# A change to a kernel

A Trainium2 kernel in raw Bass. Each change is traced through the code before it is run; then its result is given, and at the end why.

## The inputs

From the reference program:

~~~python
D_MODEL = 1024
BATCH = 1
SEQ = 256
DEPTH = 2
CHUNK = 64
EPS = 1e-6
ROPE_BASE = 10000.0
RET_HEADS = 4
RET_DIM = 128
RET_VDIM = 128
ATT_HEADS = 8
ATT_DIM = 64
ATT_LEFT_CHUNKS = 8
REL_CLIP = 128
REL_SIZE = CHUNK - 1 + REL_CLIP + 1
SB_HEADS = 16
SB_DIM = 64
SB_BLOCK = 128
N_EXPERTS = 16
N_GROUPS = 4
TOP_K = 2
D_EXPERT = 512
N_EVEN = (DEPTH + 1) // 2
N_ODD = DEPTH // 2
RET_W = RET_HEADS * RET_DIM
RET_VW = RET_HEADS * RET_VDIM
ATT_W = ATT_HEADS * ATT_DIM
EVEN_IN = 2 * RET_W + 2 * RET_VW + 3 * ATT_W
EVEN_MIX = RET_VW + ATT_W
EVEN_SPLITS = (RET_W, 2 * RET_W, 2 * RET_W + RET_VW, 2 * RET_W + 2 * RET_VW,
               2 * RET_W + 2 * RET_VW + ATT_W, 2 * RET_W + 2 * RET_VW + 2 * ATT_W)
SB_W = SB_HEADS * SB_DIM
ODD_IN = 3 * SB_W
HEAD_DIM = 64
N_A_LAYERS = DEPTH // 2
N_B_LAYERS = DEPTH - N_A_LAYERS
MEM_LEN = 256
MEM_HEADS = 4
MEM_W = MEM_HEADS * HEAD_DIM
RWKV_HEADS = (D_MODEL - MEM_W) // HEAD_DIM
RWKV_W = RWKV_HEADS * HEAD_DIM
BLOCK = 128
def setup_inputs(seed=0):
    out = dict(first_inputs(seed))
    for name, value in second_inputs(seed + 1).items():
        if name != "x":
            out[name + "_2"] = value
    return out
def setup_inputs(seed=0):
    import zlib
    import numpy as np
    out = dict(_drawn_inputs(seed))
    spreads = {}
    factors = {'att_q_norm_g': 8.0,
     'att_k_norm_g': 3.64,
     'ffn_pre_norm_2': 4.765,
     'mix_norm_2': 3.517,
     'ffn_post_norm_2': 5.769,
     'mem_norm_2': 8.0,
     'mem_q_norm_2': 8.0,
     'mem_k_norm_2': 8.0,
     'a_w_up_2': 5.368,
     'a_a0_2': 3.176,
     'a_kk_scale_2': 64.0,
     'a_k_a_2': 6.016,
     'a_lnx_g_2': 52.633,
     'a_lnx_b_2': 64.0,
     'b_q_norm_2': 8.0,
     'kv_norm_2': 22.355,
     'kv_k_norm_2': 21.697,
     'rel_bias_2': 17.36}
    for name, (base, spread) in spreads.items():
        noise = np.random.default_rng([zlib.crc32(name.encode()), seed]).standard_normal(out[name].shape)
        drawn = base * np.exp(spread * noise) if base else spread * noise
        out[name] = __import__('jax').numpy.asarray(drawn.astype(out[name].dtype))
    for name, factor in factors.items():
        out[name] = (out[name] * factor).astype(out[name].dtype)
    return out
~~~

## The kernel

This version passes the check below. Parts that the changes do not touch are left out, as marked.

~~~python
import math
from contextlib import ExitStack
import numpy as np
import concourse.bass as bass
from concourse import mybir
F32 = mybir.dt.float32
F32R = mybir.dt.float32r
I32 = mybir.dt.int32
ALU = mybir.AluOpType
ACT = mybir.ActivationFunctionType
AX = mybir.AxisListType
NRAW = 7
NSPLIT = 3
BIG = 1e30
HA, HC = 0.5, 0.5
# ... lines 16 to 21 stand in the diff
    for x in ap.shape[1:]:
        n *= x
    return n
class Gauge:
# ... lines 26 to 39 left out
    def activation(self, out, src, *args, **kw):
        return self.some(count(src))
    def tensor_reduce(self, out, src, *args, **kw):
        return self.some(count(src))
    def tensor_tensor(self, out, *args, **kw):
        return self.some(count(out))
    def tensor_scalar(self, out, *args, **kw):
        return self.some(count(out), 0.5)
# ... lines 48 to 81 left out
    def do(self, fn, *after, back=False):
        u = self.under
        self.counts[u] = n = self.counts.get(u, 0) + 1
        if self.when is not None:
            self.when[self.name + u, n] = t = self.estimate(fn, after)
            if not back:
                self.latest = max(self.latest, t)
        if not back and not u:
            self.front = n
        self.ops.append(("op", (self.name + u, fn), flat(after)))
        return (self.name + u, n)
# ... lines 93 to 119 left out
    for kind, what, toks in ops:
# ... lines 121 to 152 left out
    got, left = [None] * len(gens), list(enumerate(gens))
# ... lines 154 to 162 left out
def weave(K, *streams):
    gens = [s[0] for s in streams]
    got = [None] * len(gens)
    left = list(range(len(gens)))
    ready = [0.0] * len(gens)
    idle = set()
    def steps():
        return sum(len(l.ops) for l in K.lanes)
    while left:
        if K.dry:
            if all(i in idle for i in left):
                idle.clear()
            i = min((i for i in left if i not in idle), key=lambda i: ready[i] + streams[i][2])
            K.order.append(i)
        else:
            i = K.order.pop(0)
        n = steps()
        for l in K.lanes:
            l.latest = 0.0
        K.rot = streams[i][1]
        try:
            hint = next(gens[i])
        except StopIteration as end:
            got[i], hint = end.value, None
            left.remove(i)
        if steps() > n:
            ready[i] = max(l.latest for l in K.lanes)
            idle.clear()
        elif hint is None:
            idle.add(i)
        if hint:
            ready[i] = max(ready[i], hint)
    return got
def bc(ap, axis, n):
    a = ap.unsqueeze(axis)
    shape = list(a.shape)
    shape[axis] = n
    return a.broadcast_to(shape)
# ... lines 201 to 218 left out
NCON = _cons()
# ... lines 220 to 223 left out
        self.K = srcs[0].shape[0] // 128
# ... lines 225 to 228 left out
        self.ready = []
# ... lines 230 to 243 left out
        self.turn = list(range(n))
# ... lines 245 to 247 left out
    def claim(self, turn=None):
        turn = self.turn if turn is None else turn
        i = next(i for i in turn if i not in self.held)
        turn.remove(i)
        turn.append(i)
        self.held.add(i)
        return i
class Guess:
    def __init__(self, K):
        self.K = K
# ... lines 258 to 273 left out
        c.split = split
        c.due = self.K.pe.when.get(("due", 2 * c.n), self.came[c.n] + (1.0 if split else 0.0))
    def cut(self, early=False):
        K = self.K
# ... lines 278 to 286 left out
        K.act.us = max(K.act.us, self.came[k]) + 0.1 + n / 1200
        K.lows.us = max(K.lows.us, K.act.us + 0.14) + 0.1 + n / (960 if K.lows is K.dve else 450)
        K.act.when["due", 2 * k + i] = self.free[k] = K.lows.us
    def ok(self, c, need):
        if not c.split:
            self.K.act.when["due", 2 * c.n] = self.came[c.n]
            return [("due", 2 * c.n)]
        while ("due", 2 * c.n + need) not in self.K.act.when:
            self.cut()
        return [("due", 2 * c.n + need)]
# ... lines 297 to 299 left out
class Core:
# ... lines 301 to 305 left out
        self.lanes = (self.pe, self.act, self.dve, self.pool, self.sp)
# ... lines 307 to 325 left out
        self.bfree = Places(8)
        self.rot = [4, 5, 6, 7]
        self.smfree = Places(4)
        self.tf = {"f": [], "h": [], "l": []}
    def ps(self, b):
        return self.m["ps"][:, 512 * b:512 * b + 512]
    def con(self, name):
        a, n = CONS[name]
        return self.m["con"][:, a:a + n]
    def col(self, name, i=0, n=1):
        a, _ = COLS[name]
# ... lines 337 to 339 left out
    def bank(self):
        return self.bfree.claim(self.rot)
# ... lines 342 to 358 left out
    def ok(self, c, k=None, part=0):
        need = 1 if k is None else 2 * (part * c.one + k * c.N) // c.size
        if self.dry:
            return self.guess.ok(c, need)
        if not self.plan[c.n][1]:
            return [c.came]
        while len(c.ready) <= need:
            self.cut_piece()
        return c.ready[0:need + 1]
# ... lines 368 to 389 left out
        for i, (slot, tok) in enumerate(self.slots):
# ... lines 391 to 398 left out
        toks = [t for s, t in self.slots if s in slots]
        assert len(toks) == len(slots), (self.slots, slots)
        return toks
    def give_back(self, tok, slots=None):
# ... lines 403 to 414 left out
        assert not self.pieces and all(c is None or c.over for c in self.last_of)
# ... lines 416 to 431 left out
    def pump(self):
        go = not self.dry
        while go:
            go = False
            n = self.issued
            got = self.slot_for(n) if n < len(self.plan) else None
            if got:
                slot, free = got
                srcs, split, _ = self.plan[n]
# ... lines 441 to 466 left out
    ada = None
    def mm(self, seq, *after):
        def fn(e):
            for o, l, r, a, b in seq:
                i = e.matmul(o, l, r, start=a, stop=b)
            return i
        self.mms += 1
        if self.pieces and self.mms - self.pieces[0][0].since >= LAG:
            self.cut_piece()
        if self.dry:
            self.guess.cut(early=True)
        return self.pe.do(fn, *after)
    def tp(self, seq, *after):
        eye = self.con("eye")
        def fn(e):
            for o, i in seq:
                p = i.shape[0]
                x = e.transpose(o, i, eye[0:p, 0:p])
            return x
        return self.pe.do(fn, *after)
    def rsqrt(self, src, scale, eps, *after, slot=None):
        n = src.shape[-1]
        self.smslot = self.smfree.claim() if slot is None else slot
        at = 128 * self.smslot
        sm = self.m["sm"]
        v, y, a, b = (sm[:, at + i * 32:at + i * 32 + n] for i in range(4))
        d = self.dve
        free = self.smfree[at // 128]
        t = d.do(lambda e: e.tensor_scalar(v, src, scale, eps, ALU.mult, ALU.add), after, free)
        t = d.do(lambda e: e.tensor_scalar(y.bitcast(I32), v.bitcast(I32), -0.5, 1597463007.0, ALU.mult, ALU.add), t)
        for _ in range(3):
            t = d.do(lambda e: e.scalar_tensor_tensor(a, y, -0.5, y, ALU.mult, ALU.mult), t)
            t = d.do(lambda e: e.tensor_tensor(b, a, v, ALU.mult), t)
            t = d.do(lambda e: e.scalar_tensor_tensor(y, b, 1.5, y, ALU.add, ALU.mult), t)
        return y, t
    def rsqrt_pool(self, src, scale, low, *after, slot=None):
        n = src.shape[-1]
        self.smslot = self.smfree.claim() if slot is None else slot
# ... lines 505 to 509 left out
        first = t
        p = self.pool
        t = p.do(lambda e: e.tensor_scalar(y.bitcast(I32), v.bitcast(I32), -0.5, 1597463007.0, ALU.mult, ALU.add), t)
        for _ in range(3):
# ... lines 514 to 517 left out
        return y, t, first
    def row_stats(self, x, xtok, junk, jfree, pool=False):
        slot = self.smfree.claim()
        ss = self.m["ss"][:, slot * 2:slot * 2 + 2]
        ts = None
        for b in range(2):
            ts = self.act.do(lambda e, b=b: e.activation(junk, x[:, b, :], ACT.Square, accum_out=ss[:, b:b + 1]),
                             xtok[b], jfree, self.smfree[slot], ts)
# ... lines 526 to 531 stand in the diff
        m = self.m
        hf, hh, hl = (m[n][:, :].rearrange("p (k n) -> p k n", k=8) for n in ("htf", "hth", "htl"))
        plain, halves = [], []
        parts = len(xtok[0])
        def turn(kp):
            b = self.bank()
            p = self.ps(b)
            i = kp * 2 * parts // nk
            return b, self.tp([(p[:, j * 256 + tb * 128:j * 256 + tb * 128 + 128],
                                x[:, tb, (2 * kp + j) * 128:(2 * kp + j) * 128 + 128]) for j in range(2) for tb in range(2)],
                              xtok[0][i], xtok[1][i], self.bfree[b], self.ready)
        turned = {}
        if early:
# ... lines 545 to 547 left out
            scale, shift, tok = scale()
        for kp in range(nk // 2):
# ... lines 550 to 583 left out
def ffn(K, norm, w_in, w_out, early=None):
    m = K.m
    X = m["x"]
    F = w_in.shape[1] // 2
    S = F // 256
    fence = K.quiet = K.fence()
    K.rot = [4, 5, 6, 7]
    junk = K.ar(0, 1024)
    diag = K.ar(1024, 256)
    R = K.ar(1280, 256)
    G = [K.ar(1536 + 512 * i, 512) for i in range(2)]
    V = [K.ar(2560 + 512 * i, 512) for i in range(2)]
    AH = [m["ah"][:, 512 * i:512 * i + 512] for i in range(2)]
    AL = [m["al"][:, 512 * i:512 * i + 512] for i in range(2)]
    _, ht = K.make_ht(X, K.xtok, norm)
    st = {}
    def stats():
# ... lines 601 to 604 left out
        th = K.dve.do(lambda e: e.tensor_scalar(st["half"], r, 0.5, None, ALU.mult), t, fence)
        K.smfree[K.smslot] = [th]
# ... lines 607 to 610 left out
        t = K.mm([(K.ps(b)[:, 128 * i:128 * i + 128], K.con("ones"), diag[:, 128 * i:128 * i + 128], i == 0, i == 1)
                  for i in range(2)], ds, K.bfree[b])
        st["R"] = K.act.do(lambda e: e.activation(R, K.ps(b)[:, 0:256], ACT.Copy), t, fence)
        K.bfree[b] = [st["R"]]
# ... lines 615 to 630 left out
    for s in range(S + 1):
# ... lines 632 to 635 left out
        if s < S:
# ... lines 637 to 652 left out
            th = K.act.do(lambda e, i=i: e.activation(AH[i], G[i], ACT.Copy), t, afree[i])
# ... lines 654 to 676 left out
    for half in range(2):
        for tb in range(2):
            xs = X[:, tb, 512 * half:512 * half + 512]
            b = tb * 2 + half
            t = K.dve.do(lambda e, xs=xs, b=b, tb=tb: e.scalar_tensor_tensor(xs, K.ps(b), st["half"][:, tb:tb + 1], xs, ALU.mult, ALU.add),
                         last[tb, half], st["th"])
            K.bfree[b] = [t]
            K.xtok[tb][half] = [t]
class Ada:
    def __init__(self, K, bank):
        self.K, self.bank = K, bank
        self.todo = [(l, g, k) for l in range(2) for g in range(3) for k in range(8)]
        self.got = {}
# ... lines 690 to 692 left out
        self.ca = K.dve.do(lambda e: e.tensor_copy(ca[:, :].rearrange("p (k r) -> p k r", r=32), bc(m["ss"][:, 8:16], 2, 32)), t)
        self.free = None
    def step(self, n=1):
        K = self.K
        m = K.m
        for _ in range(n):
            if not self.todo:
                return
            l, g, k = self.todo.pop(0)
            c = K.take(K.t["ada_w"][l][128 * k:128 * k + 128, 2048 * g:2048 * g + 2048], False)
            p = K.ps(self.bank)
            seq = [(p[32 * j:32 * j + 32, :], m["ca"][:, 32 * k:32 * k + 32], c.raw(0, 512 * j, 512 * j + 512), k == 0, k == 7)
                   for j in range(4)]
            t = K.mm(seq, K.ok(c), self.ca, K.bfree[self.bank])
            K.done(c, t)
            if k == 7:
                self.close(l, g, t)
    def close(self, l, g, t):
        K = self.K
# ... lines 712 to 718 left out
        src = p.rearrange("p (c j r) -> p j c r", c=4, j=4)[:, :, :, 0:1].rearrange("p j c r -> p j (c r)")
        t = K.dve.do(lambda e: e.tensor_tensor(m["mod"][:, at:at + 16].rearrange("p (j c) -> p j c", j=4), src,
                                               K.col("adb", at, 16).rearrange("p (j c) -> p j c", j=4), ALU.add), t, K.ready)
        K.bfree[self.bank] = [t]
        self.got[l, g] = t
# ... lines 724 to 728 left out
    def affine(self, l, which):
        K = self.K
        sh, t1 = self.cols(l, 3 * which)
        sc, t2 = self.cols(l, 3 * which + 1)
# ... lines 733 to 735 left out
        return out, sh, [t, t1]
    def gate(self, l, which, diag, free, banks):
        K = self.K
        g, t = self.cols(l, 3 * which + 2)
        t = K.dve.do(lambda e: e.tensor_tensor(diag.rearrange("p (k n) -> p k n", k=8), bc(K.con("eye"), 1, 8), bc(g, 2, 128), ALU.mult),
                     t, free)
        toks = []
        for h in range(2):
            b = banks[h]
            q = K.mm([(K.ps(b), K.con("ones"), diag[:, 512 * h:512 * h + 512], True, True)], t, K.bfree[b])
            q = K.act.do(lambda e, h=h, b=b: e.activation(K.m["gb"][:, 512 * h:512 * h + 512], K.ps(b), ACT.Copy), q, K.gbfree)
            K.bfree[b] = [q]
            toks.append(q)
# ... lines 749 to 759 stand in the diff
    b = [K.bank(), K.bank()]
    rows = src.shape[0] // 128
    step = 4 if n > 256 else 8
    t = None
    for c in range(rows // step):
        w = K.take(src[128 * step * c:128 * step * (c + 1), c0:c0 + n], True)
        yield w.due
        for k4 in range(step):
            k = step * c + k4
            seq = []
            for tb in range(2):
                seq += three(K.ps(b[tb])[:, 0:n], K.hi(k, 128 * tb, 128 * tb + 128), K.lo(k, 128 * tb, 128 * tb + 128),
                             w.hi(k4, 0, n), w.lo(k4, 0, n), k == 0, k == rows - 1)
# ... lines 773 to 776 left out
class Product:
    def __init__(self, K, src, ht, hi=None, lo=None):
        self.K, self.src, self.ht = K, src, ht
        self.hi, self.lo = hi or K.hi, lo or K.lo
        self.parts = src.shape[0] // 256
        self.toks = {}
        self.begun = 0
    def part(self, c):
        K, ht = self.K, self.ht
        w = K.take(self.src[256 * c:256 * c + 256, :], True)
        yield w.due
        first, last = self.begun == 0, self.begun == self.parts - 1
        self.begun += 1
        for half in range(2):
# ... lines 791 to 802 left out
        for half in range(2):
            for tb in range(2):
                do(tb, half, self.K.ps(tb * 2 + half), self.toks[tb, half])
        self.K.tf = {n: [self.toks[1, 1]] for n in "fhl"}
# ... lines 807 to 811 left out
def add_gated(K, tmp, gtok, free):
    X = K.m["x"]
# ... lines 814 to 821 left out
        K.xtok[tb][half] = [t]
        K.gbfree = [t]
# ... lines 824 to 828 left out
    slot = K.smfree.claim()
# ... lines 830 to 832 left out
    r, t, _ = K.rsqrt_pool(s, 1.0 / dim, (eps, ALU.add), t, slot=slot)
# ... lines 834 to 836 left out
    K.smfree[slot] = [t]
# ... lines 838 to 840 left out
    slot = K.smfree.claim()
# ... lines 842 to 845 left out
    K.smfree[K.smslot] = [t]
    return t
def pair_t(K, T, pairs, dst, scale, tok, free):
    toks = []
# ... lines 850 to 857 left out
        K.bfree[b] = [t]
# ... lines 859 to 861 left out
    toks = []
# ... lines 863 to 874 left out
        K.bfree[b] = [t]
# ... lines 876 to 879 left out
        self.K, self.q, self.kb, self.v, self.negbias, self.P, self.T, self.stat, self.toks = K, q, kb, v, negbias, P, T, stat, toks
# ... lines 881 to 884 left out
        self.ex, self.sc, self.tt = {}, {}, {}
# ... lines 886 to 890 left out
        K, n0 = self.K, self.n0
# ... lines 892 to 911 left out
        toks = []
        for d, ib, src, o, col in todo:
# ... lines 914 to 924 left out
        K = self.K
# ... lines 926 to 928 left out
        for j, (_, _, o, _) in enumerate(self.parts(p)):
            d = K.dve.do(lambda e, o=o, w=weights[:, j:j + 1]: e.tensor_scalar(o, o, w, None, ALU.mult), tok, self.ex[p])
        self.sc[p] = [d]
    def turned(self, p, j=None):
        K = self.K
# ... lines 934 to 953 left out
        j, tok = self.tt[p]
        T = self.T[j]
        n = 128 * len(self.blocks)
        seq = []
# ... lines 958 to 966 left out
    def values(self, p, done):
        K = self.K
        b = K.bank()
        t = self.products(p, K.ps(b)[:, 0:256], K.bfree[b])
        K.bfree[b] = [done(p, K.ps(b)[:, 0:256], t)]
    def run(self, pairs, done):
        late = min(2, len(self.P) - 1)
        later = late + min(1, len(self.T) - 1)
        for i in range(pairs + later):
            if i < pairs:
                self.scores(i)
                yield
            if 0 <= i - min(1, late) < pairs:
                self.scaled(i - min(1, late))
            if 0 <= i - late < pairs:
                self.turned(i - late)
                yield
            if 0 <= i - later < pairs:
                self.values(i - later, done)
                yield
def to_halves(K, k0, free, ready):
    def done(p, ps, t):
        k = k0 + p
        h, l = K.hi(k, 0, 256), K.lo(k, 0, 256)
        a = K.act.do(lambda e: e.activation(h, ps, ACT.Copy), t, free)
        d = K.dve.do(lambda e: e.tensor_tensor(l, ps, h, ALU.subtract), a, t, free)
        ready[k] = [d]
        return d
    return done
def relative_bias(K):
    F, H = K.ar(4096, 384), K.ar(5120, 2048)
    tf = K.ld("evb", F[0:8, 127:319], K.t["relb"])
# ... lines 999 to 1001 left out
    s2 = K.ld("scr", H.rearrange("p (h n) -> p h n", h=8),
              bass.AP(K.m["scr"].tensor, 0, [[1, 128], [384, 8], [1, 256]]), s1, lane=K.pool)
    return H, s2
def even(K, ada):
    m, t = K.m, K.t
    A = K.ar
    w = t["even_w_in"][0]
    fence = K.fence()
    D = K.dve.do
    P = [A(1024 * i, 1024).rearrange("p (b n) -> p b n", b=2) for i in range(7)]
    RQ, RK, RV, RG, AQ, AK, AV = P
    xn = A(7168, 2048).rearrange("p (b n) -> p b n", b=2)
# ... lines 1014 to 1017 left out
    H, s2 = K.relative_bias
    K.rot = [0, 1, 2, 3]
# ... lines 1020 to 1022 left out
        K.ahead = 0
        K.narrow()
        return ada.affine(0, 0)
    _, ht = K.make_ht(xn, xt, affine, early=True)
    K.ahead = 1
# ... lines 1028 to 1030 left out
    toks = {}
# ... lines 1032 to 1034 left out
        for tb in range(2):
# ... lines 1036 to 1039 left out
        toks = []
# ... lines 1041 to 1050 left out
        m1 = A(7168, 1024).rearrange("p (b h n) -> p b h n", b=2, h=4)
        m2 = A(8192, 1024).rearrange("p (b h z n) -> p b h z n", b=2, h=4, z=2)
# ... lines 1053 to 1061 left out
    def steps(n):
        for _ in range(n):
            ada.step()
            yield
    W = [0, 1, 2, 3]
    run_all(group(0))
    _, r1 = weave(K, (group(1), W, 0), (rotary(RQ, toks[0], [tx]), W, 0))
    _, r2, _ = weave(K, (group(2), W, 0), (rotary(RK, toks[1], [tx, r1]), W, 0), (steps(3), W, HA))
    _, tb_, _ = weave(K, (group(3, ACT.Silu), W, 0), (turn_bias(), [4, 5], 0), (steps(3), W, HA))
# ... lines 1071 to 1075 left out
    def retention():
# ... lines 1077 to 1099 left out
        def values(h):
            s = ST[h % 2]
            c = slice(128 * h, 128 * h + 128)
            q = K.mm([(K.ps(ob[0])[:, c], s[:, 0:128], RV[:, 0, c], True, True),
                      (K.ps(ob[1])[:, c], s[:, 128:256], RV[:, 0, c], True, False),
                      (K.ps(ob[1])[:, c], s[:, 256:384], RV[:, 1, c], False, True)], st[h], toks[2], K.bfree[ob[0]], K.bfree[ob[1]])
            sfree[h % 2] = [q]
            return q
# ... lines 1108 to 1118 left out
        slot = K.smfree.claim()
# ... lines 1120 to 1122 left out
        r, a, _ = K.rsqrt_pool(s, 1.0 / 128, (1e-6, ALU.add), a, slot=slot)
# ... lines 1124 to 1129 left out
        K.smfree[slot] = [d]
# ... lines 1131 to 1134 left out
    KB, QT = A(7168, 2048), A(1024, 1024)
    def others():
        yield from group(4)
        _, nq = yield from together(group(5), norm_of(4, [fence, tb_]))
        def ready():
# ... lines 1140 to 1145 left out
        _, (tq, nk, tz) = yield from together(group(6), ready())
# ... lines 1147 to 1149 left out
    (tq, tk), (ret, tv), _ = weave(K, (others(), W, HC), (retention(), [4, 5, 6], 0), (steps(6), W, HA))
    last_proj = K.pe.name, K.pe.counts[""]
    K.rot = [0, 1, 2, 3]
    K.tf = {"f": [], "h": [last_proj], "l": [last_proj]}
    _, ht = K.make_ht(cat, [[[ret]], [[ret]]], K.con("ones")[:, 0:8], nk=4)
    ht = dict(enumerate(ht))
    bufs = [A(9216, 768), A(9984, 768), A(4096, 768)]
    att = Attention(K, lambda p: QT[:, 256 * p:256 * p + 256], lambda p: KB[:, 512 * p:512 * p + 512],
                    lambda h, jb: AV[:, jb, 64 * h:64 * h + 64], lambda h: bias[:, 256 * h:256 * h + 256], True,
                    [(b[:, 0:512], b[:, 512:768]) for b in bufs], [A(10752, 768), A(11520, 768)], m["st"][:, 0:32], lambda p: [tq[p], tk[p], toks[6]], [ret, tq, tk, tb_])
    out = Product(K, t["even_w_out"][0], ht)
    def filler():
        yield from out.part(0)
# ... lines 1163 to 1169 stand in the diff
def proj_f(*args):
    return run_all(projecting_f(*args))
def projecting_f(K, src, c0, ht):
    b = [K.bank(), K.bank()]
# ... lines 1174 to 1188 left out
def odd(K, ada):
    m, t = K.m, K.t
    A = K.ar
    w = t["odd_w_in"][0]
    fence = K.fence()
    W, S = [0, 1, 2, 3], [4, 5, 6]
    QB, KT = A(0, 4096), A(4096, 2048)
    V = A(6144, 2048).rearrange("p (b n) -> p b n", b=2)
    xn = A(8192, 2048).rearrange("p (b n) -> p b n", b=2)
    hf = m["htf"]
# ... lines 1199 to 1203 left out
    K.rot = S
    ada.step(OA)
    sc, sh, ta = ada.affine(1, 0)
    K.rot = W
    _, ht = K.make_ht(xn, xt, sc, sh, tok=ta)
    tx = K.pe.name, K.pe.counts[""]
    tm = K.ld("oddm", mask, t["oddm"], fence, ht)
    tok, ready = {}, {}
# ... lines 1212 to 1276 left out
        (z, _), (c, _) = ring("z", p), ring("b", p)
# ... lines 1278 to 1280 left out
    def sums(p):
        (l1, zi), (c, _) = ring("z", p), ring("b", p)
        b = [K.bank(), K.bank()]
        later = l1[:, 512:768]
        x = K.mm([(K.ps(b[0]), K.con("after"), l1[:, 0:512], True, False),
                  (K.ps(b[0]).rearrange("p (x n) -> p x n", x=2)[:, :, 128:256], K.con("ones"), later.rearrange("p (x n) -> p x n", x=2), False, True)],
                 st[p]["l1"], K.bfree[b[0]])
        y = K.mm([(K.ps(b[1])[:, 0:256], K.con("after"), later, True, True)], K.bfree[b[1]])
# ... lines 1289 to 1294 left out
    def values(p):
        a, ci = ring("b", p)
        b = K.bank()
        seq = []
        for x in range(2):
            o, h = K.ps(b)[64 * x:64 * x + 64, 0:256], 64 * (2 * p + x)
            seq += [(o, V[:, 0, h:h + 64], a[:, 256 * x:256 * x + 256], True, False),
                    (o[:, 128:256], V[:, 1, h:h + 64], a[:, 512 + 128 * x:640 + 128 * x], False, True)]
        x = K.mm(seq, st[p]["a"], tok["v", p // 4], K.bfree[b])
        rfree["b"][ci] = [x]
        h, l, src = hi(p, 0, 256), lo(p, 0, 256), K.ps(b)[:, 0:256]
        free = fence if p < 4 else over["proj"]
        y = K.act.do(lambda e: e.activation(h, src, ACT.Copy), x, free)
        z = K.dve.do(lambda e: e.tensor_tensor(l, src, h, ALU.subtract), y, free)
        K.bfree[b] = [z]
        ready[p] = [z]
# ... lines 1311 to 1335 left out
def moe(K, ada, l):
    m, t = K.m, K.t
    A = K.ar
# ... lines 1339 to 1341 left out
    H = A(0, 2048)
# ... lines 1343 to 1347 left out
    XS = [m["htf"][:, :], get(2048)[0]]
    GS, US, SG, HE, DS = get(512)[0], get(512)[0], get(512)[0], get(512)[0], get(1024)[0]
    C2, CT = get(256, 2), get(256, 2)
    xXS, xHE, xUS = get(1024)[0], get(512, 3), get(512)[0]
    HH, HL = m["hth"][:, :], m["htl"][:, :]
    SE = [m["ah"][:, 512 * i:512 * i + 512] for i in range(2)]
    rw, rb, w4 = m["rw"][:, 0:128], m["rw"][:, 128:144], get(4)[0]
# ... lines 1355 to 1452 stand in the diff
        for k2 in range(4):
            b = K.bank()
            p = K.ps(b)
            seq = []
            for j in range(2):
                k = 2 * k2 + j
                for tb in range(2):
                    for hx in (HH, HL):
# ... lines 1461 to 1467 stand in the diff
                                                              bias=sh[:, k:k + 1], scale=sc[:, k:k + 1]), q, fr("xs", g % 2))
            K.bfree[b] = [q]
            out.append(q)
        return out
    def places(p_, j, weigh, C, name):
        io = iota[:, 64 * j:64 * j + 64]
        for tb in range(2):
            for i in range(2):
# ... lines 1476 to 1482 stand in the diff
    def spread(C, ct, tok, name, nct):
        b = K.bank()
        p = K.ps(b)
        q = K.tp([(p[:, 128 * tb:128 * tb + 128], C[:, 128 * tb:128 * tb + 128]) for tb in range(2)], tok, K.bfree[b])
        free[name, 0] = [q]
        q = K.act.do(lambda e: e.activation(ct, p[:, 0:256], ACT.Copy), q, fr(*nct))
        K.bfree[b] = [q]
        return q
    def gather2(p_, j):
        x = places(p_, j, False, C2[0], "c2x")
        out = []
        for k4 in range(2):
            b = K.bank()
            p = K.ps(b)
            q = K.mm([(p[:, 128 * k:128 * k + 128], H[:, 1024 * tb + 512 * k4 + 128 * k:1024 * tb + 512 * k4 + 128 * k + 128],
                       C2[0][:, 128 * tb:128 * tb + 128], tb == 0, tb == 1) for k in range(4) for tb in range(2)], x, th, K.bfree[b])
            free["c2x", 0] = [q]
            for j_ in range(4):
                k = 4 * k4 + j_
                q = K.act.do(lambda e, p=p, k=k, j_=j_: e.activation(xXS[:, 128 * k:128 * k + 128], p[:, 128 * j_:128 * j_ + 128], ACT.Identity,
                                                                     bias=sh[:, k:k + 1], scale=sc[:, k:k + 1]), q, fr("xxs"))
            K.bfree[b] = [q]
            out.append(q)
        return out
    def rows_in(w, x, out, txs, nx, no):
        b = K.bank()
        p = K.ps(b)
# ... lines 1510 to 1516 stand in the diff
        return q, y
    def turn(src, tok, name):
        b = K.bank()
        q = K.tp([(K.ps(b)[:, 128 * j:128 * j + 128], src[:, 128 * j:128 * j + 128]) for j in range(4)], tok, K.bfree[b])
        free[name] = [q]
        return b, q
    def silu(bq):
        b, q = bq
        q = K.act.do(lambda e: e.activation(SG, K.ps(b), ACT.Silu), q, fr("sg"))
# ... lines 1526 to 1553 left out
    def maybe(least, at, body):
        old, oldb = dict(free), [flat(x) for x in K.bfree]
        keep = [(ln, ln.ops, ln.under, dict(ln.counts)) for ln in lanes]
        for ln in lanes:
# ... lines 1558 to 1560 left out
        for ln, ops, under, base in keep:
# ... lines 1562 to 1564 left out
            ln.ops.append(("if", ("cnt", least, more, inner), []))
        for k, v in free.items():
            if k not in old or old[k] is not v:
                free[k] = flat([v, old.get(k, start)])
        for i in range(8):
# ... lines 1570 to 1576 stand in the diff
        for ln in lanes:
            ln.ops.append(("load", ("cnt", m["cnt"][0:1, p_:p_ + 1]), flat(tcnt)))
        g4 = p_ // 2
        xs = XS[g4 % 2]
# ... lines 1581 to 1584 left out
        def weights(src, rows):
            return [[K.take(src[2 * p_ + i][rows * c:rows * c + rows, :], False) for i in range(2)] for c in range(2)]
# ... lines 1587 to 1609 left out
        ts = silu(bg)
        the = {}
        def more(js):
            def body():
                for j in js:
                    a = xt["xs", 1] if j == 1 else gather2(p_, j)
                    q, u_ = rows_in(w, extra, xUS, a, ("xxs", 0), ("xus", 0))
                    s_ = silu(turn(xHE[j - 1], xt[j], ("xhe", j)))
                    the[j] = times(turn(xUS, u_, ("xus", 0)), xHE[j - 1], s_, ("xhe", j))
                return q
            return body
        if p_ > 1:
            scatter(DS, CT[(p_ - 1) % 2], tds, tct, ("ds", 0), ("ct", (p_ - 1) % 2))
        th_ = times(turn(US, tu, ("us", 0)), HE, ts, ("he", 0))
        if p_ < 7:
            tplace = places(p_ + 1, 0, True, C2[1], "c2")
        q1 = maybe(65, "u", lambda: [more([1])(), maybe(129, "m", more([2, 3]))])
        release(w, q, q1)
        if p_ % 2 == 1 and p_ < 6:
            gt[g4 + 1] = gather4(g4 + 1, tpick)
# ... lines 1630 to 1636 stand in the diff
                for j in js:
                    q, d = down(w, xHE[j - 1], xXS, the[j], ("xhe", j), ("xxs", 0))
                    c = spread(C2[0], xUS[:, 0:256], places(p_, j, True, C2[0], "c2x"), "c2x", ("xus", 0))
                    scatter(xXS, xUS[:, 0:256], d, c, ("xxs", 0), ("xus", 0))
                return q
            return body
        if p_ == 0:
            scatter(DS, CT[0], tds, tct, ("ds", 0), ("ct", 0), a=True)
# ... lines 1645 to 1647 left out
    q = scatter(DS, CT[1], tds, tct, ("ds", 0), ("ct", 1), z=True)
# ... lines 1649 to 1665 left out
def mem_kv(K, l, xm, tm, kk, sq, tmp, KB, V, fence, over):
# ... lines 1667 to 1673 left out
    _, ht = yield from K.making_ht(xm, mt, K.col("memn", 8 * l, 8))
# ... lines 1675 to 1691 left out
def mem_att(K, q, tq, KB, V, tkv, room, free, done, q2=None):
# ... lines 1693 to 1700 left out
    att = Attention(K, lambda p: QT[:, 256 * p:256 * p + 256], lambda p: KB[:, 512 * p:512 * p + 512],
# ... lines 1702 to 1714 left out
def add_plain(K):
    X = K.m["x"]
# ... lines 1717 to 1743 left out
def amix(K):
# ... lines 1745 to 1770 left out
    D, A, P_, G = K.dve.do, K.act.do, K.pool.do, K.mm
# ... lines 1772 to 1794 left out
    WA, SGL = LO[:, 0:256], LO[:, 256:512]
# ... lines 1796 to 1815 left out
    SW, CS, AA, DD, EP, EQ, KK, SQ = (prep[:, 256 * j:256 * j + 256] for j in range(8))
    RR = room.get(256)
    free = {}
    def fr(*names):
        return [free.get(n, fence) for n in names]
# ... lines 1821 to 1935 left out
    NB_ = []
# ... lines 1937 to 1946 left out
    def matrices(p, rd):
# ... lines 1948 to 1963 left out
        def steps(*fns):
            for fn in fns:
                for h in range(2):
                    fn(h, NB_[h], T[h])
                    yield
# ... lines 1969 to 2106 left out
        for h in range(2):
            B = NB_[h]
# ... lines 2109 to 2279 left out
def shared_kv(K):
# ... lines 2281 to 2283 left out
    KB, V = K.ar(7680, 3072), K.ar(10752, 1536).rearrange("p (b n) -> p b n", b=2)
# ... lines 2285 to 2308 left out
def bmix(K):
    m, t = K.m, K.t
    A, D, G = K.act.do, K.dve.do, K.mm
# ... lines 2312 to 2350 left out
    W, S = [0, 1, 2, 3], [4, 5, 6, 7]
# ... lines 2352 to 2454 left out
def finish(K):
    toks = [K.ld("out", K.t["out"].rearrange("o (b p) d -> p (o b) d", p=128), K.m["x"], K.xtok)]
    K.sp.ops.append(("wait", None, toks))
    K.sp.ops.append(("wait", None, flat(K.fence())))
# ... lines 2459 to 2485 left out
def program(nc, t, which=ALL):
    stack = ExitStack()
    with stack:
# ... lines 2489 to 2503 left out
        mem["scr"] = nc.dram_tensor("scratch", [32, 384], F32).ap()
# ... lines 2505 to 2607 left out
~~~

## The check

Each version is built for the chip and then run in the instruction-level simulator with its race detector on. The run must end, and the outputs must be finite and agree with the reference within bounds. A version can fail by a data race, a semaphore race, a deadlock, NaN or inf, wrong values, a read of memory that it has not written, or a refusal by the build. The simulator fills memory that was never written with NaN and refuses most reads of bytes that still belong to an earlier tile.

## Change 1, to the kernel above

~~~diff
--- before.py
+++ after.py
@@ -16,6 +16,7 @@
 RE, RF = 0.3, 0.3
 RA, RB, RD = 0, 2, 0
 OA, OB, OC = 4, 0, 0.5
+HM = 0.5
 LAG = 6
 def count(ap):
     n = 1
@@ -526,6 +527,18 @@
         if pool:
             return self.rsqrt_pool(ss, 1.0 / 1024, (1e-6, ALU.add), ts, slot=slot)[0:2]
         return self.rsqrt(ss, 1.0 / 1024, 1e-6, ts, slot=slot)
+    def half_squares(self, x, xtok, junk, jfree, slot, h):
+        out = self.m["hn"][:, 32 * slot:32 * slot + 4]
+        o = slice(512 * h, 512 * h + 512)
+        t = None
+        for b in range(2):
+            t = self.act.do(lambda e, b=b: e.activation(junk[:, o], x[:, b, o], ACT.Square, accum_out=out[:, 2 * h + b:2 * h + b + 1]),
+                            xtok[b][h], jfree, self.smfree[slot], t)
+        return t
+    def half_stats(self, toks, slot):
+        ss, out = self.m["ss"][:, slot * 2:slot * 2 + 2], self.m["hn"][:, 32 * slot:32 * slot + 4]
+        t = self.dve.do(lambda e: e.tensor_tensor(ss, out[:, 0:2], out[:, 2:4], ALU.add), toks, self.smfree[slot])
+        return self.rsqrt(ss, 1.0 / 1024, 1e-6, t, slot=slot)
     def make_ht(self, *args, **kw):
         return run_all(self.making_ht(*args, **kw))
     def making_ht(self, x, xtok, scale, shift=None, split=True, nk=8, tok=None, early=False):
@@ -749,11 +762,15 @@
         return toks, q
 def normed(K, xn, fence):
     X = K.m["x"]
-    r, t = K.row_stats(X, K.xtok, xn[:, 0, :], fence)
-    a = K.act.do(lambda e: e.activation(xn[:, 0, :], X[:, 0, :], ACT.Copy, scale=r[:, 0:1]), t, fence)
-    d = K.dve.do(lambda e: e.tensor_scalar(xn[:, 1, :], X[:, 1, :], r[:, 1:2], None, ALU.mult), t, fence)
-    K.smfree[K.smslot] = [a, d]
-    return [[[a], [a]], [[d], [d]]]
+    slot = K.smfree.claim()
+    r, t = K.half_stats([K.half_squares(X, K.xtok, xn[:, 0, :], fence, slot, h) for h in range(2)], slot)
+    got = [[], []]
+    for h in range(2):
+        o = slice(512 * h, 512 * h + 512)
+        got[0].append([K.act.do(lambda e, o=o: e.activation(xn[:, 0, o], X[:, 0, o], ACT.Copy, scale=r[:, 0:1]), t, fence)])
+        got[1].append([K.dve.do(lambda e, o=o: e.tensor_scalar(xn[:, 1, o], X[:, 1, o], r[:, 1:2], None, ALU.mult), t, fence)])
+    K.smfree[slot] = got
+    return got
 def proj(*args):
     return run_all(projecting(*args))
 def projecting(K, src, c0, n, ht):
@@ -1163,7 +1180,7 @@
         yield from out.part(1)
         g, _ = ada.gate(0, 0, A(2048, 1024), [tv, ret], [5, 6])
         return g
-    _, g, _ = weave(K, (att.run(4, to_halves(K, 4, last_proj, ht)), [4, 5, 6], 0), (filler(), W, HC), (steps(12), W, HA))
+    _, g, _ = weave(K, (att.run(4, to_halves(K, 4, last_proj, ht)), [4, 5, 6], 0), (filler(), W, HC), (steps(4), W, HA))
     run_all(out.part(2))
     run_all(out.part(3))
     out.apply(add_gated(K, A(3072, 1024), g, [tv, ret]))
@@ -1355,98 +1372,146 @@
     R = [get(32)[0] for _ in range(10)]
     s8 = [get(8)[0] for _ in range(6)]
     sc, sh, ta = ada.affine(l, 1)
-    K.rot = [0, 1, 2, 3, 4, 5, 6, 7]
+    K.rot = [0, 1, 2, 3, 4, 5, 6]
     D = K.dve.do
     s, sel, eq, o1, o2, s2, ch, cm, pm, u = R
-    xw, cw = DS[:, 0:128], DS[:, 128:144]
+    X = m["x"]
+    iota = K.con("iota")
     K.tf["f"] = [K.tf["f"], fence]
-    plain, _ = K.make_ht(m["x"], K.xtok, sc, tok=ta, split=False)
-    r, ts = K.row_stats(m["x"], K.xtok, XS[1][:, 0:1024], fence)
-    slot = K.smslot
-    xr = D(lambda e: e.tensor_tensor(xw.rearrange("p (k n) -> p k n", n=16), rw.rearrange("p (k n) -> p k n", n=16), bc(sh, 2, 16), ALU.mult), K.ready, ta, fence)
-    xr = D(lambda e: e.tensor_reduce(cw, xw.rearrange("p (k n) -> p n k", n=16), AX.X, ALU.add), xr)
-    X = m["x"]
-    th = [K.act.do(lambda e, tb=tb: e.activation(H[:, 1024 * tb:1024 * tb + 1024], X[:, tb, :], ACT.Copy, scale=r[:, tb:tb + 1]), ts, xr) for tb in range(2)]
-    thh = [D(lambda e, tb=tb: e.tensor_copy(HH[:, 1024 * tb:1024 * tb + 1024], H[:, 1024 * tb:1024 * tb + 1024]), th[tb], K.tf["h"], fence)
-           for tb in range(2)]
-    thl = K.pool.do(lambda e: e.tensor_tensor(HL, H, HH, ALU.subtract), thh, th, K.tf["l"], fence)
-    hf = m["htf"][:, :].rearrange("p (k n) -> p k n", k=8)
-    b = K.bank()
-    q = K.mm([(K.ps(b)[:, 0:16], K.con("ones"), cw, True, True)], xr, K.bfree[b])
-    xr = K.act.do(lambda e, p=K.ps(b): e.activation(cw, p[:, 0:16], ACT.Copy), q)
-    K.bfree[b] = [xr]
-    b = K.bank()
-    p = K.ps(b)
-    q = K.mm([(p[32 * (k % 4):32 * (k % 4) + 32, 0:256], m["rw"][:, 16 * k:16 * k + 32], hf[:, k, :], k < 4, k >= 4) for k in range(8)],
-             plain, K.ready, K.bfree[b])
-    thx = q
-    q = K.act.do(lambda e, p=p: e.activation(SG[:, 0:256], p[:, 0:256], ACT.Copy), q, fence)
-    K.bfree[b] = [q]
-    b = K.bank()
-    p = K.ps(b)
-    q = K.mm([(p[:, 16 * tb:16 * tb + 16], SG[:, 128 * tb:128 * tb + 128], K.con("fold"), True, True) for tb in range(2)], q, K.bfree[b])
-    for tb in range(2):
-        x = D(lambda e, tb=tb: e.scalar_tensor_tensor(s[:, 16 * tb:16 * tb + 16], p[:, 16 * tb:16 * tb + 16], r[:, tb:tb + 1], cw, ALU.mult, ALU.add),
-              q, ts, xr, fence)
-    K.bfree[b] = [x]
-    q = K.act.do(lambda e: e.activation(s, s, ACT.Sigmoid), x)
-    K.smfree[slot] = [x, th]
-    start = [fence, thx, x]
     def q4(x):
         return x.rearrange("p (g n) -> p g n", n=4)
     def b4(x):
         return bc(x, 2, 4)
-    def first(src, mx, out, tok):
-        a = D(lambda e: e.tensor_tensor(q4(eq), q4(src), b4(mx), ALU.is_equal), tok)
+    def pick(g, tpm, tok):
+        se = SE[g % 2]
+        for tb in range(2):
+            for i in range(4):
+                n = 16 * tb + 4 * g + i
+                x = D(lambda e, tb=tb, i=i, n=n: e.tensor_scalar(se[:, 256 * tb + 64 * i:256 * tb + 64 * i + 64], iota[:, 0:64],
+                                                                 pm[:, n:n + 1], None, ALU.is_equal), tpm, tok)
+        return x
+    def route():
+        slot = K.smfree.claim()
+        junk = XS[1][:, 0:1024]
+        hf = m["htf"][:, :].rearrange("p (k n) -> p k n", k=8)
+        sums, plain = [], {}
+        def turn(kp, *lanes):
+            b = K.bank()
+            q = K.tp([(K.ps(b)[:, j * 256 + tb * 128:j * 256 + tb * 128 + 128], X[:, tb, (2 * kp + j) * 128:(2 * kp + j) * 128 + 128])
+                      for j in range(2) for tb in range(2)], K.xtok[0][kp // 2], K.xtok[1][kp // 2], K.bfree[b], K.ready)
+            yield
+            for j in range(2):
+                k = 2 * kp + j
+                src, a = K.ps(b)[:, 256 * j:256 * j + 256], sc[:, k:k + 1]
+                if lanes[j] is K.act:
+                    plain[k] = K.act.do(lambda e, k=k, src=src, a=a: e.activation(hf[:, k, :], src, ACT.Copy, scale=a), q, ta, K.tf["f"])
+                else:
+                    plain[k] = D(lambda e, k=k, src=src, a=a: e.tensor_scalar(hf[:, k, :], src, a, None, ALU.mult), q, ta, K.tf["f"])
+            K.bfree[b] = [plain[2 * kp], plain[2 * kp + 1]]
+        rw, xw, cw = m["rw"][:, 0:128], DS[:, 0:128], DS[:, 128:144]
+        xr = D(lambda e: e.tensor_tensor(xw.rearrange("p (k n) -> p k n", n=16), rw.rearrange("p (k n) -> p k n", n=16), bc(sh, 2, 16), ALU.mult), K.ready, ta, fence)
+        xr = D(lambda e: e.tensor_reduce(cw, xw.rearrange("p (k n) -> p n k", n=16), AX.X, ALU.add), xr)
+        w = D(lambda e: e.tensor_scalar(w4, iota[:, 0:4], -1.0, 4.0, ALU.mult, ALU.add), K.ready, fence)
+        sums.append(K.half_squares(X, K.xtok, junk, fence, slot, 0))
+        yield from turn(0, K.act, K.act)
+        yield from turn(1, K.act, K.act)
+        sums.append(K.half_squares(X, K.xtok, junk, fence, slot, 1))
+        r, ts = K.half_stats(sums, slot)
+        yield from turn(2, K.act, K.dve)
+        yield from turn(3, K.act, K.dve)
+        b = K.bank()
+        q = K.mm([(K.ps(b)[:, 0:16], K.con("ones"), cw, True, True)], xr, K.bfree[b])
+        xr = K.act.do(lambda e, p=K.ps(b): e.activation(cw, p[:, 0:16], ACT.Copy), q)
+        K.bfree[b] = [xr]
+        b = K.bank()
+        p = K.ps(b)
+        for half in range(2):
+            q = K.mm([(p[32 * (k % 4):32 * (k % 4) + 32, 0:256], m["rw"][:, 16 * k:16 * k + 32], hf[:, k, :], k < 4, k >= 4)
+                      for k in range(4 * half, 4 * half + 4)], [plain[k] for k in range(4 * half, 4 * half + 4)], K.ready, K.bfree[b])
+        thx = q
+        yield
+        q = K.act.do(lambda e, p=p: e.activation(SG[:, 0:256], p[:, 0:256], ACT.Copy), q, fence)
+        K.bfree[b] = [q]
+        th, thh, thl = {}, {}, {}
+        def rows(tb, high):
+            o = slice(1024 * tb, 1024 * tb + 1024)
+            if high:
+                thh[tb] = K.act.do(lambda e: e.activation(HH[:, o], X[:, tb, :], ACT.Copy, scale=r[:, tb:tb + 1]), ts, K.tf["h"], fence)
+            else:
+                th[tb] = K.act.do(lambda e: e.activation(H[:, o], X[:, tb, :], ACT.Copy, scale=r[:, tb:tb + 1]), ts, fence)
+                thl[tb] = K.pool.do(lambda e: e.tensor_tensor(HL[:, o], H[:, o], HH[:, o], ALU.subtract), th[tb], thh[tb], K.tf["l"], fence)
+        b = K.bank()
+        p = K.ps(b)
+        q = K.mm([(p[:, 16 * tb:16 * tb + 16], SG[:, 128 * tb:128 * tb + 128], K.con("fold"), True, True) for tb in range(2)], q, K.bfree[b])
+        rows(0, True)
+        yield
+        for tb in range(2):
+            x = D(lambda e, tb=tb: e.scalar_tensor_tensor(s[:, 16 * tb:16 * tb + 16], p[:, 16 * tb:16 * tb + 16], r[:, tb:tb + 1], cw, ALU.mult, ALU.add),
+                  q, ts, xr, fence)
+        K.bfree[b] = [x]
+        q = K.act.do(lambda e: e.activation(s, s, ACT.Sigmoid), x)
+        rows(0, False)
+        rows(1, True)
+        rows(1, False)
+        K.smfree[slot] = [x, *th.values(), *thh.values()]
+        yield
+        m1, m2, gs, gm, den, _ = s8
+        a = D(lambda e: e.tensor_tensor(sel.rearrange("p (b n) -> p b n", b=2), s.rearrange("p (b n) -> p b n", b=2), bc(rb, 1, 2), ALU.add), q, K.ready, fence)
+        a = D(lambda e: e.tensor_reduce(m1, q4(sel), AX.X, ALU.max), a)
+        a = D(lambda e: e.tensor_tensor(q4(eq), q4(sel), b4(m1), ALU.is_equal), a)
+        yield
         a = D(lambda e: e.tensor_tensor(q4(eq), q4(eq), bc(w4, 1, 8), ALU.mult), a, w)
         a = D(lambda e: e.tensor_reduce(s8[5], q4(eq), AX.X, ALU.max), a)
-        return D(lambda e: e.tensor_tensor(q4(out), q4(eq), b4(s8[5]), ALU.is_equal), a)
-    w = D(lambda e: e.tensor_scalar(w4, K.con("iota")[:, 0:4], -1.0, 4.0, ALU.mult, ALU.add), K.ready, fence)
-    m1, m2, gs, gm, den, _ = s8
-    a = D(lambda e: e.tensor_tensor(sel.rearrange("p (b n) -> p b n", b=2), s.rearrange("p (b n) -> p b n", b=2), bc(rb, 1, 2), ALU.add), q, K.ready, fence)
-    a = D(lambda e: e.tensor_reduce(m1, q4(sel), AX.X, ALU.max), a)
-    a = first(sel, m1, o1, a)
-    a = D(lambda e: e.scalar_tensor_tensor(s2, o1, -BIG, sel, ALU.mult, ALU.add), a)
-    a = D(lambda e: e.tensor_reduce(m2, q4(s2), AX.X, ALU.max), a)
-    a = first(s2, m2, o2, a)
-    a = D(lambda e: e.tensor_tensor(gs, m1, m2, ALU.add), a)
-    a = D(lambda e: e.tensor_reduce(gm[:, 0:2], q4(gs), AX.X, ALU.max), a)
-    a = D(lambda e: e.tensor_tensor(q4(gs), q4(gs), b4(gm[:, 0:2]), ALU.is_equal), a)
-    a = D(lambda e: e.tensor_tensor(q4(gs), q4(gs), bc(w4, 1, 2), ALU.mult), a)
-    a = D(lambda e: e.tensor_reduce(gm[:, 0:2], q4(gs), AX.X, ALU.max), a)
-    a = D(lambda e: e.tensor_tensor(q4(gs), q4(gs), b4(gm[:, 0:2]), ALU.is_equal), a)
-    a = D(lambda e: e.tensor_tensor(ch, o1, o2, ALU.add), a)
-    a = D(lambda e: e.tensor_tensor(q4(ch), q4(ch), b4(gs), ALU.mult), a)
-    tch = a
-    b = K.bank()
-    p3 = K.ps(b)
-    q = K.mm([(p3[:, 0:16], K.con("before"), ch[:, 0:16], True, True),
-              (p3[:, 16:32], K.con("before"), ch[:, 16:32], True, False), (p3[:, 16:32], K.con("ones"), ch[:, 0:16], False, True),
-              (p3[:, 32:48], K.con("ones"), ch[:, 0:16], True, False), (p3[:, 32:48], K.con("ones"), ch[:, 16:32], False, True)],
-             tch, K.bfree[b])
-    a = D(lambda e: e.tensor_tensor(u, s, ch, ALU.mult), tch)
-    a = D(lambda e: e.tensor_reduce(den[:, 0:2], u.rearrange("p (b n) -> p b n", b=2), AX.X, ALU.add), a)
-    a = D(lambda e: e.reciprocal(den[:, 0:2], den[:, 0:2]), a)
-    a = D(lambda e: e.tensor_tensor(cm.rearrange("p (b n) -> p b n", b=2), u.rearrange("p (b n) -> p b n", b=2), bc(den[:, 0:2], 2, 16), ALU.mult), a)
-    c = D(lambda e: e.tensor_reduce(m["cnt"][:, :], p3[:, 32:48].rearrange("p (n a) -> p n a", a=2), AX.X, ALU.max), q)
-    tcnt = c
-    a = D(lambda e: e.scalar_tensor_tensor(pm, p3[:, 0:32], 1.0, ch, ALU.add, ALU.mult), q, a)
-    K.bfree[b] = [a, c]
-    tpm = D(lambda e: e.tensor_scalar(pm, pm, -1.0, None, ALU.add), a)
+        a = D(lambda e: e.tensor_tensor(q4(o1), q4(eq), b4(s8[5]), ALU.is_equal), a)
+        yield
+        a = D(lambda e: e.scalar_tensor_tensor(s2, o1, -BIG, sel, ALU.mult, ALU.add), a)
+        a = D(lambda e: e.tensor_reduce(m2, q4(s2), AX.X, ALU.max), a)
+        yield
+        g = D(lambda e: e.tensor_tensor(gs, m1, m2, ALU.add), a)
+        a = D(lambda e: e.tensor_tensor(q4(eq), q4(s2), b4(m2), ALU.is_equal), a)
+        g = D(lambda e: e.tensor_reduce(gm[:, 0:2], q4(gs), AX.X, ALU.max), g)
+        a = D(lambda e: e.tensor_tensor(q4(eq), q4(eq), bc(w4, 1, 8), ALU.mult), a)
+        yield
+        g = D(lambda e: e.tensor_tensor(q4(gs), q4(gs), b4(gm[:, 0:2]), ALU.is_equal), g)
+        a = D(lambda e: e.tensor_reduce(s8[5], q4(eq), AX.X, ALU.max), a)
+        g = D(lambda e: e.tensor_tensor(q4(gs), q4(gs), bc(w4, 1, 2), ALU.mult), g)
+        a = D(lambda e: e.tensor_tensor(q4(o2), q4(eq), b4(s8[5]), ALU.is_equal), a)
+        yield
+        g = D(lambda e: e.tensor_reduce(gm[:, 0:2], q4(gs), AX.X, ALU.max), g)
+        a = D(lambda e: e.tensor_tensor(ch, o1, o2, ALU.add), a)
+        g = D(lambda e: e.tensor_tensor(q4(gs), q4(gs), b4(gm[:, 0:2]), ALU.is_equal), g)
+        yield
+        a = D(lambda e: e.tensor_tensor(q4(ch), q4(ch), b4(gs), ALU.mult), a, g)
+        tch = a
+        b = K.bank()
+        p3 = K.ps(b)
+        q = K.mm([(p3[:, 0:16], K.con("before"), ch[:, 0:16], True, True),
+                  (p3[:, 16:32], K.con("before"), ch[:, 16:32], True, False), (p3[:, 16:32], K.con("ones"), ch[:, 0:16], False, True),
+                  (p3[:, 32:48], K.con("ones"), ch[:, 0:16], True, False), (p3[:, 32:48], K.con("ones"), ch[:, 16:32], False, True)],
+                 tch, K.bfree[b])
+        yield
+        a = D(lambda e: e.scalar_tensor_tensor(pm, p3[:, 0:32], 1.0, ch, ALU.add, ALU.mult), q, tch)
+        tpm = D(lambda e: e.tensor_scalar(pm, pm, -1.0, None, ALU.add), a)
+        got.append(pick(0, tpm, [fence, thx]))
+        c = D(lambda e: e.tensor_reduce(m["cnt"][:, :], p3[:, 32:48].rearrange("p (n a) -> p n a", a=2), AX.X, ALU.max), q)
+        K.bfree[b] = [a, c]
+        a = D(lambda e: e.tensor_tensor(u, s, ch, ALU.mult), tch)
+        a = D(lambda e: e.tensor_reduce(den[:, 0:2], u.rearrange("p (b n) -> p b n", b=2), AX.X, ALU.add), a)
+        a = D(lambda e: e.reciprocal(den[:, 0:2], den[:, 0:2]), a)
+        a = D(lambda e: e.tensor_tensor(cm.rearrange("p (b n) -> p b n", b=2), u.rearrange("p (b n) -> p b n", b=2), bc(den[:, 0:2], 2, 16), ALU.mult), a)
+        yield
+        return [fence, thx, x], list(th.values()), [*thh.values(), *thl.values()], tpm, a, c
+    def steps(n):
+        for _ in range(n):
+            ada.step()
+            yield
+    got = []
+    (start, th, thh, tpm, tcm, tcnt), _ = weave(K, (route(), K.rot, 0), (steps(8 if l == 0 else 0), K.rot, HM))
     K.rot = [4, 5, 6, 7]
     free = {}
     lanes = (K.pe, K.act, K.dve)
     def fr(name, i=0):
         return free.get((name, i), start)
-    iota = K.con("iota")
-    def pick(g):
-        se = SE[g % 2]
-        for tb in range(2):
-            for i in range(4):
-                n = 16 * tb + 4 * g + i
-                x = D(lambda e, tb=tb, i=i, n=n: e.tensor_scalar(se[:, 256 * tb + 64 * i:256 * tb + 64 * i + 64], iota[:, 0:64],
-                                                                 pm[:, n:n + 1], None, ALU.is_equal), tpm, fr("se", g % 2))
-        return x
     def gather4(g, tok):
         xs, se = XS[g % 2], SE[g % 2]
         out = []
@@ -1461,7 +1526,7 @@
                         c = 1024 * tb + 128 * k
                         seq.append((p[:, 256 * j:256 * j + 256], hx[:, c:c + 128], se[:, 256 * tb:256 * tb + 256],
                                     len(seq) % 4 == 0, len(seq) % 4 == 3))
-            q = K.mm(seq, tok, thh, thl, K.bfree[b])
+            q = K.mm(seq, tok, thh, K.bfree[b])
             free["se", g % 2] = [q]
             for k in (2 * k2, 2 * k2 + 1):
                 q = K.act.do(lambda e, k=k, p=p: e.activation(xs[:, 256 * k:256 * k + 256], p[:, 256 * (k % 2):256 * (k % 2) + 256], ACT.Identity,
@@ -1476,7 +1541,7 @@
                 n = 16 * tb + 2 * p_ + i
                 d = C[:, 128 * tb + 64 * i:128 * tb + 64 * i + 64]
                 if weigh:
-                    x = D(lambda e, d=d, n=n: e.tensor_scalar(d, io, pm[:, n:n + 1], cm[:, n:n + 1], ALU.is_equal, ALU.mult), tpm, fr(name))
+                    x = D(lambda e, d=d, n=n: e.tensor_scalar(d, io, pm[:, n:n + 1], cm[:, n:n + 1], ALU.is_equal, ALU.mult), tpm, tcm, fr(name))
                 else:
                     x = D(lambda e, d=d, n=n: e.tensor_scalar(d, io, pm[:, n:n + 1], None, ALU.is_equal), tpm, fr(name))
         return x
@@ -1510,7 +1575,7 @@
         for c in range(2):
             seq = [(p[64 * i:64 * i + 64, :], x(4 * c + k, i), w[c][i].raw(k, 0, 512), c == 0 and k == 0, c == 1 and k == 3)
                    for k in range(4) for i in range(2)]
-            q = K.mm(seq, txs, K.ok(w[c][0]), K.ok(w[c][1]), K.bfree[b])
+            q = K.mm(seq, txs[len(txs) * c // 2:len(txs) * (c + 1) // 2], K.ok(w[c][0]), K.ok(w[c][1]), K.bfree[b])
         free[nx] = [q]
         y = K.act.do(lambda e: e.activation(out, p, ACT.Copy), q, fr(*no))
         K.bfree[b] = [y]
@@ -1570,7 +1635,7 @@
             K.bfree[i] = flat([K.bfree[i], oldb[i]])
         return out
     wg, wu, wd = t["exp_w_gate"][l], t["exp_w_up"][l], t["exp_w_down"][l]
-    gt = {0: gather4(0, pick(0))}
+    gt = {0: gather4(0, got[0])}
     tds = tct = None
     tplace = places(0, 0, True, C2[1], "c2")
     for p_ in range(8):
@@ -1630,7 +1695,7 @@
         w = weights(wd, 256)
         q, tds = down(w, HE, DS, th_, ("he", 0), ("ds", 0))
         if p_ % 2 == 0 and p_ < 6:
-            tpick = pick(g4 + 1)
+            tpick = pick(g4 + 1, tpm, fr("se", (g4 + 1) % 2))
         tct = newct
         def more(js):
             def body():
~~~

### Trace

1. Hunks in order.
 - `HM = 0.5` is a new weave weight.
 - `half_squares` and `half_stats` use `m["hn"]` at 32*slot, `m["ss"]`, `m["sm"]` and `smfree`.
 - `normed` now works in half rows.
 - The last attention weave takes `steps(4)` where it took 12.
 - The head of `moe` becomes a generator `route()` on banks 0-6, woven with 8 `ada` steps when l == 0. HH moves from DVE to ACT, and HL is split per block.
 - `gather4` waits on a merged `thh`. `places` gains `tcm`. `rows_in` slices `txs`. `pick` takes its tokens as arguments.

2. `half_squares`: h=0 writes `out` columns 0 and 1, and h=1 writes columns 2 and 3. `half_stats` adds `out[:, 0:2]` to `out[:, 2:4]`, so column b becomes the whole-row sum. Within one h both b write the same junk slice, and the b=1 call waits on `t` of b=0. The two h use columns 0:512 and 512:1024. The returned token is b=1's, which carries b=0's.

3. Is `hn` wide enough and allocated? Slots 0..3 need columns up to 100. The allocation of `hn` is left out, and the diff adds none, so the name must already be there. That stays open. Its reuse is covered by `self.smfree[slot]` on each write. The claimed slot is passed to `rsqrt` through `slot=slot`, so no second slot is claimed.

4. `normed`: the junk is xn[:, 0, :], later overwritten by the ACT copy that waits on `t`, which descends from both halves. `o=o` is bound in the lambdas. The result is `[[[a0],[a1]],[[d0],[d1]]]`. In `making_ht`, parts is 2 and i = kp*4//8 gives 0, 0, 1, 1. kp=1 reads columns 256:512 (half 0), and kp=2 reads 512:768 (half 1). Each turn waits for the half that it reads.

5. Ada counts. A group is eight steps, closed at k == 7. `affine(0,0)` needs group 0, hence 8 steps if its unseen lines take exactly that. Then 3+3+6 makes 20, and the new 4 makes 24: all three groups of l=0. `gate(0,0)` uses column block 2, in group 1, ready at 16. `affine(0,1)` uses blocks 3 and 4, in groups 1 and 2, ready at 24. The eight steps in `moe` close (1,0) at 32, the total the old 12 reached. `ada.step(OA)` in `odd` then starts where it did before.

6. Would an open ada accumulation share its bank? The streams of `odd` use 0-3 and 4-6, which suggests bank 7 for ada; its constructor call is not printed. `route` now leaves 7 out of its rotation. The weave ends only when both generators end, so eight steps are done and `close` has set `K.bfree[self.bank]` before `K.rot = [4, 5, 6, 7]`. The group is closed by then.

7. `route`, turns. kp=0 and 1 use two ACT reads. kp=2 and 3 call `turn(k, K.act, K.dve)`: ACT reads bank columns 0:256 and DVE reads 256:512, each waiting only for `q`. They are disjoint reads of data that nothing rewrites before `K.bfree[b]` has both tokens, so no byte hazard exists. The Trainium skill's PSUM page does say that ACT and DVE reads of one bank and quadrant at the same time collide, even read against read. No printed line orders the two. What remains is whether the race detector counts two reads. How the left-out part of `making_ht` evacuated its banks is not shown either. This is the main risk.

8. The router matmul: k=0..3 start in partitions 0, 32, 64, 96, and k=4..7 accumulate there. The first call waits plain[0..3], the second plain[4..7]. Different 32-partition column tiles make separate zero regions, so each start clears only its own. `hf` at k=7 is written before the second call. `SG` is copied with `p=p` bound. The later DVE lambda uses `p` late, but `p` is not reassigned after the fold bank; the next one is named `p3`.

9. `cw`: the DVE reduce writes it, the ones matmul reads it, and the ACT copy overwrites it after `q`. The score op waits that `xr`. `xw` lies in DS, whose later writers come after x. `junk` in XS[1] is likewise older than x, through `ts`.

10. `rows`: the order is HH(0), H(0), HH(1), H(1), so `thh[tb]` exists when HL(tb) is issued. HH waits `K.tf["h"]` and HL waits `K.tf["l"]`. HH is ACT's rounding of X*r and H is the full X*r, both from the same operands, so HL is the remainder. The dropped `xr` wait on H carried the fence, which is now named. `K.smfree[slot]` keeps x, H and HH, all the readers of r.

11. Top-2 chain. `eq` is rewritten for m2 after s2 and m2, which descend from o1's read. `s8[5]` is likewise rewritten in the chain. Chain g writes gs and gm only, after m1 and m2. `ch` is multiplied with `a, g`, joining both. The formula for o2 equals the old `first`. `w` reaches the second multiply through the first.

12. p3: pm waits q and tch, and cnt waits q. `K.bfree[b] = [a, c]` is set while `a` is still the pm op. Then cm is built and its token returned as `tcm`. Is cm read before it is ready? `places` with weigh waits `tpm, tcm`; the other branch reads pm only. `pick(0)` writes SE[0] after fence, and later picks wait on `fr("se", ...)`.

13. The returned tuple has six values and unpacks into six. `thh` contains both HH and HL, so `gather4` still covers all four writes. `gather2` reads H and waits `th`, now a list.

14. `rows_in`: `gather4` gives four tokens, one per two k. c=0 takes tokens 0 and 1, for k 0..3, and c=1 takes 2 and 3. `gather2` gives two tokens, so c=0 takes the one for k 0..3. A one-element list would leave c=0 with no wait. `xt["xs", 1]` is filled in left-out lines. The printed producers return lists of four and two, so the slices match.

15. Weighing. Counts, reuse and values close wherever the lines are printed. The riskiest new access is the paired ACT and DVE read of one bank in `turn(2, ...)`. Its bytes are disjoint and `K.bfree[b]` closes the reuse, but simultaneity is not excluded. If the detector counts read against read, a bank conflict comes first. The other open point is `hn`. The forecast is a pass, with a bank conflict as the main alternative.

Verdict before the run: it passes the check (chance of passing: 66 in 100).

### Result

The version failed with a data race.

~~~text
PsumBankConflict: PSUM bank conflict (core 0): DVE READ(b_ps) and the earlier Activation READ(b_ps) both use PSUM bank 2, partitions 0-31, and nothing orders them: the earlier instruction is Activation instruction #126 and engine DVE is only synchronized with Activation instructions through #125.
Prior Instruction I-18774 : ACT Activation wait:S[s_pe]>=156 out=[dt.float32@b_htf_set+1024:[[2048, 128], [1, 256]]] in=[dt.float32@b_ps_set+1024:[[4096, 128], [1, 256]], 0, dt.float32@b_aff_set+12:[[32, 128], [1, 1]], 0] func=ActivationFunctionType.Copy  update:S[s_act]++1
Current Instruction I-23861 : DVE TensorScalarPtr wait:S[s_pe]>=156 out=[dt.float32@b_htf_set+1280:[[2048, 128], [1, 256]]] in=[dt.float32@b_ps_set+1280:[[4096, 128], [1, 256]], dt.float32@b_aff_set+13:[[32, 128], [1, 1]]] op0=AluOpType.mult reverse0=False op1=AluOpType.bypass reverse1=False apply_transpose=False is_tensor_scalar_addr=False is_scalar_tensor_tensor=False is_tensor_tensor_scan=False negate_second_output=False  update:S[s_dve]++1
~~~

## Trying a fix

Step 7 found this. The ACT read at `b_ps_set+1024` is k=4 and the DVE read at +1280 is k=5: both PSUM bank 2, both waiting only `s_pe`>=156. DVE knows Activation through #125, not #126. The DVE read needs `plain[k - 1]`, which also mends k=7 in `turn(3, ...)`.

~~~diff
--- before.py
+++ after.py
@@ -1407,5 +1407,5 @@
                     plain[k] = K.act.do(lambda e, k=k, src=src, a=a: e.activation(hf[:, k, :], src, ACT.Copy, scale=a), q, ta, K.tf["f"])
                 else:
-                    plain[k] = D(lambda e, k=k, src=src, a=a: e.tensor_scalar(hf[:, k, :], src, a, None, ALU.mult), q, ta, K.tf["f"])
+                    plain[k] = D(lambda e, k=k, src=src, a=a: e.tensor_scalar(hf[:, k, :], src, a, None, ALU.mult), q, plain[k - 1], ta, K.tf["f"])
             K.bfree[b] = [plain[2 * kp], plain[2 * kp + 1]]
         rw, xw, cw = m["rw"][:, 0:128], DS[:, 0:128], DS[:, 128:144]
~~~

DVE is the second lane of kp=2 and kp=3, so `plain[4]` and `plain[6]` exist when k=5 and k=7 are issued, and each DVE read follows the ACT read of its bank. ACT waits for no DVE read there, so no cycle arises. The other printed banks of `route` are each read by one engine. The build completed with `hn`, which speaks for its allocation. Left over is a later fault in the routing chain or the moved ada steps, hidden until now. A pass is likely. Chance of passing: 85 in 100.

The patched version passed the check.

The patched version passes, which confirms the missing order between the two reads; it was not run on a chip. The patch cures the fault. In `turn(2, ...)` and `turn(3, ...)` DVE still takes the second read, but gives up its overlap with ACT's read of the same bank. Only the DVE branch of `turn` carries the token: a call with DVE first and ACT second would need it in the ACT branch. No run tested the other hunks alone.

## Why change 1 failed

The deciding rule is on the PSUM page of the Trainium skill: two engines may not access one bank and 32-partition quadrant at once, reads against reads and disjoint columns included. The checker enforces it. Before the change this work went through `make_ht`, whose evacuation lines are left out, so what kept its banks safe is not shown.

On a chip, overlapping reads raise `PSUM_COLLISION`, and the page measured mostly wrong data for colliding readers. This kernel on a chip: not run.

The trace in hindsight. Step 7 had the exact pair and the right rule, then left it open: "What remains is whether the race detector counts two reads." Step 15 still forecast a pass. The page makes no exception for reads and reports the error on every execute of such pairs when the streams overlap. The check lists a data race as a failure, and step 7 had already stated that no printed line orders the two. That was enough to forecast a failure by a data race.

Step 7 also raised how `making_ht` emptied its banks before the change, which does not order these two reads. Step 15 called the `K.bfree[b]` reuse closed, which is true but answers another question.

The open point in step 3, the width of `hn`, was no fault under the check: the patched version keeps those lines.

To carry over. When a change divides the evacuation of one PSUM bank between ACT and DVE and both touch the same 32-partition quadrant, look for an order, direct or through other waits, from one engine's access to the other's. A shared wait on TensorE does not order the two, and disjoint columns or two reads do not excuse it.
